# Re-placement of the staged first-layer weight tiles in the shared SBUF arena for the later super-blocks, with their slot rotation and load schedule

A Trainium2 kernel in Tile, reviewed for correctness before it was run.

## The reference

~~~python
import numpy as np
from scipy.special import erf
def setup_inputs():
    batch, m, k, h, n = 16, 512, 768, 3072, 768
    return {
        "x": np.random.randn(batch, m, k).astype(np.float32),
        "w1": np.random.randn(k, h).astype(np.float32),
        "b1": np.random.randn(h).astype(np.float32),
        "w2": np.random.randn(h, n).astype(np.float32),
    }
def reference(x: np.ndarray, w1: np.ndarray, b1: np.ndarray,
              w2: np.ndarray) -> np.ndarray:
    y = np.matmul(x, w1) + b1
    y = 0.5 * y * (1.0 + erf(y / np.sqrt(2.0)))
    return np.matmul(y, w2).astype(np.float32)
import numpy as _np_drawn
_drawn = setup_inputs
def setup_inputs():
    _np_drawn.random.seed(137043012)
    return _drawn()
~~~

## The kernel before

This version produced NaN or inf:

~~~text
NonfiniteError: the PE array's copy of I-3393's weights has 239 nan elements, 1.458740234375%
~~~

Parts that the change does not touch are left out, as marked.

~~~python
from contextlib import ExitStack
import concourse.bass as bass
import concourse.tile as tile
from concourse import bass_utils, mybir
from concourse._compat import with_exitstack
from concourse.masks import make_identity
FP32 = mybir.dt.float32
F16 = mybir.dt.float16
P = 128
ADD = mybir.AluOpType.add
SUB = mybir.AluOpType.subtract
GELU = mybir.ActivationFunctionType.Gelu
PSUM = bass.MemoryType.PSUM
B11, B21, T1, B22, T3, T2, T4 = range(7)
RAW = {B11: (0, 0), T1: (0, 1), B21: (1, 0), B22: (1, 1)}
@with_exitstack
def kernel_body(
    ctx: ExitStack,
    tc: tile.TileContext,
    x: bass.AP,
    w1: bass.AP,
    b1: bass.AP,
    w2: bass.AP,
    out: bass.AP,
):
    nc = tc.nc
    B, M, K = x.shape
    H = w1.shape[1]
    N = w2.shape[1]
    R = B * M
    SB = 1024
    RH = SB // 2
    nsb = R // SB
    KQ = K // P // 2
    NH = H // P // 2
    N2 = N // 2
    NU = RH // P
    xr = x.rearrange("b (s p) k -> p (b s) k", p=P)
    orr = out.rearrange("b (s p) n -> p (b s) n", p=P)
    w1r = w1.rearrange("(kc p) c -> p kc c", p=P)
    w2r = w2.rearrange("(hc s p) n -> p s hc n", s=2, p=P)
    NQ = NH // 2
    N4 = N2 // 2
    FQ = 2 * N4
    wp = ctx.enter_context(tc.tile_pool(name="wp", bufs=1))
    pp = ctx.enter_context(tc.tile_pool(name="pp", bufs=1, space=PSUM))
    dp = ctx.enter_context(tc.tile_pool(name="dp", bufs=1, space=bass.MemoryType.DRAM))
    w1s = [dp.tile([P, 7 * KQ * P], F16, name=f"w1s{n}") for n in range(NH)]
    w2s = {(p, q): dp.tile([P, NQ, N4], F16, name=f"w2s{p}{q}")
           for p in range(1, 8) for q in range(1, 8)}
    ONE = 2
    WB = NQ * N4
    SBUFS = NH * RH
    LB = NQ * 2 * P
    RING = 10
    PAR = 2 * RH * N2 // P
    GR = 4 * NH * RH
    XT_N, XS_N = 4 * KQ * RH, 3 * KQ * RH
    WT_N = 7 * KQ * P
    W2_N = 2 * NH * N4
    GS_N = NH * P
    o_pw = 2 * GR
    o_wt = o_pw + 3 * 1024
    o_tmp = o_wt + 3 * WT_N
    o_x0 = o_tmp + 8 * RH
    o_x1 = o_x0 + W2_N + 2 * GS_N + W2_N
    o_w2 = o_x1 + XT_N + XS_N
    o_ring = o_wt + 2 * WT_N
    o_sum = o_ring + RING * WB
    o_lev = o_sum + 2 * SBUFS
    o_par = o_lev + 8 * LB
    assert XT_N + XS_N <= o_x1 - o_x0 and 2 * GS_N + PAR <= XT_N and W2_N <= XS_N
    assert 2 * XT_N + XS_N + 2 * WT_N + 3 * K <= GR
    arena = wp.tile([P, max(o_w2 + 4 * W2_N, o_par + 4 * PAR)], F16, name="arena")
    def cut(off, n, pattern=None, **dims):
        ap = arena[:, off:off + n]
        return ap.rearrange(pattern, **dims) if pattern else ap
    def halves(off):
        return [cut(off + h * (GR // 2), GR // 2, "p (c a r) -> p c a r", c=NH, a=2)
                for h in range(2)]
    Gs = [halves(0), halves(GR)]
    def g_of(sb):
        return Gs[min(sb, 1)]
    def xt_at(off):
        return cut(off, XT_N, "p (a c r) -> p a c r", a=2, c=2 * KQ)
    def xs_at(off):
        return [cut(off + k * (XS_N // 3), XS_N // 3, "p (c r) -> p c r", c=KQ)
                for k in range(3)]
    XTs = {0: xt_at(o_x0), 1: xt_at(o_x1)}
    XSs = {0: xs_at(o_x0 + XT_N), 1: xs_at(o_x1 + XT_N)}
    for sb in range(2, nsb):
        XTs[sb] = xt_at(sb % 2 * XT_N)
        XSs[sb] = xs_at(2 * XT_N)
    def wt_at(off):
        return cut(off, WT_N)
    def w1_raw(wt):
        return wt[:, 0:4 * KQ * P].rearrange("p (k c) -> p k c", c=2 * P)
    def w1_op(wt, slot):
        raw = wt[:, 0:4 * KQ * P].rearrange("p (a k b c) -> p a b k c", a=2, k=KQ, b=2)
        if slot in RAW:
            return raw[:, RAW[slot][0], RAW[slot][1]]
        return wt[:, slot * KQ * P:(slot + 1) * KQ * P].rearrange("p (k c) -> p k c", c=P)
    o_wt2 = 2 * XT_N + XS_N
    wt_own = [wt_at(o_wt + k * WT_N) for k in range(3)]
    W2P = 2 * W2_N
    o_far = [o_w2 + W2P, o_w2 + W2P + WT_N, o_w2 + W2P + 2 * WT_N, o_w2 + W2P - WT_N]
    slots = dict(enumerate([wt_at(o_wt + k * WT_N) for k in range(3)] + [wt_at(o) for o in o_far]))
    slots.update({7: slots[0], 8: slots[1], 9: slots[2], 10: slots[3], 11: slots[4]})
    wt_late = [wt_at(o_wt2), wt_at(o_wt2 + WT_N)] + wt_own[:2]
    wt_far = [wt_at(o_lev + k * WT_N) for k in range(4)]
    xh_late = [cut(o_wt2 + 2 * WT_N + k * K, K) for k in range(3)]
    pws = [cut(o_pw + k * 1024, 1024).bitcast(FP32) for k in range(3)]
    ring = [cut(o_ring + k * WB, WB, "p (c n) -> p c n", c=NQ) for k in range(RING)]
    GA, GB = [cut(o_sum + k * SBUFS, SBUFS, "p (c r) -> p c r", c=NH) for k in range(2)]
    lev = [[cut(o_lev + (4 * b + k) * LB, LB, "p (c r) -> p c r", c=NQ) for k in range(4)]
           for b in range(2)]
    lev0 = [cut(o_par + PAR + k * LB, LB, "p (c r) -> p c r", c=NQ) for k in range(4)]
    par = [cut(o_par + k * PAR, PAR).bitcast(FP32).rearrange(
        "p (r t h n) -> p r t h n", r=2, t=2, h=2) for k in range(4)]
    def tmp_at(off):
        return cut(off, 4 * RH).bitcast(FP32).rearrange("p (a r) -> p a r", a=2)
    tmps = [tmp_at(o_par + 3 * k * PAR) for k in range(2)]
    tmps0 = [tmp_at(o_lev + 4 * k * RH) for k in range(2)]
    tmps1 = [tmp_at(o_tmp + 4 * k * RH) for k in range(2)]
    o_stage = o_wt + 2 * WT_N
    stage = [cut(o_stage + k * WB, WB, "p (c n) -> p c n", c=NQ)
             for k in range((o_x0 - o_stage) // WB)]
    w2rows = [cut(o_w2 + k * W2P, W2P, "p (c n) -> p c n", c=NH) for k in range(2)]
    w2v = {}
    for k, pair in enumerate(((B11, T3), (B21, B22))):
        for m, slot in enumerate(pair):
            w2v[slot] = w2rows[k][:, :, m * N2:(m + 1) * N2].rearrange("p c (h n) -> p h c n", h=2)
    for slot, off in ((T2, o_x0), (T1, o_x0 + W2_N + 2 * GS_N), (T4, o_x1 + XT_N)):
        w2v[slot] = cut(off, W2_N, "p (h c n) -> p h c n", h=2, c=NH)
    GS = [cut(o, GS_N, "p (c r) -> p c r", c=NH)
          for o in (o_x0 + W2_N, o_x0 + W2_N + GS_N, o_x1, o_x1 + GS_N)]
    osbs = [cut(o, PAR).bitcast(FP32).rearrange("p (a n) -> p a n", a=2)
            for o in (o_wt, o_x1 + 2 * GS_N)]
    par1, par4 = [cut(o, PAR).bitcast(FP32).rearrange("p (r t h n) -> p r t h n", r=2, t=2, h=2)
                  for o in (o_wt, o_x1 + 2 * GS_N)]
    par11 = cut(o_w2, W2P).bitcast(FP32).rearrange("p (c n) -> p c n", c=NH)[:, 0:8, 0:N4].rearrange(
        "p (r t h) n -> p r t h n", r=2, t=2)
    osbs1 = [cut(XT_N + k * PAR, PAR).bitcast(FP32).rearrange("p (a n) -> p a n", a=2)
             for k in range(2)]
    def lev_strip(c, r):
        return [Gs[0][k // 2][:, c:c + NQ, k % 2, r:r + 2 * P] for k in range(4)]
    b1t = wp.tile([P, 2 * NH], FP32, name="b1t")
    ident = wp.tile([P, P], F16, name="ident")
    bX = [pp.tile([P, 512], FP32, name=f"bX{k}") for k in range(2)]
    bY = [pp.tile([P, 512], FP32, name=f"bY{k}") for k in range(2)]
    bZ = pp.tile([P, 512], FP32, name="bZ")
    bW = pp.tile([P, 512], FP32, name="bW")
    bT = [pp.tile([P, 2 * KQ, P], F16, name=f"bT{k}") for k in range(2)]
    with tc.manual_schedule():
        soon, queue, late, slow = [], [], [], []
        def tt(o, a, b, op):
            nc.vector.tensor_tensor(out=o, in0=a, in1=b, op=op)
        def later(n, f, q=None):
            (queue if q is None else q).append((70 + n * 0.52, f))
        def sums(ns):
            for q in (soon, queue):
                while q and ns >= q[0][0] * 0.6:
                    ns -= q[0][0]
                    q.pop(0)[1]()
        def flush(q):
            while q:
                q.pop(0)[1]()
        wts = {}
        def hi_of(n):
            sb, k = divmod(n, NH)
            return k if sb < ONE else k // 2 + NQ * (k % 2)
        def load_wt(n):
            hi = hi_of(n)
            if n >= NH:
                k = n % NH
                wts[n] = wt_far[k - 4] if 4 <= k < 8 else wt_late[k % 4]
                nc.sync.dma_start(out=wts[n], in_=w1s[hi][:])
                return
            wts[n] = slots[n]
            nc.gpsimd.dma_start(out=w1_raw(wts[n]), in_=w1r[:, :, 2 * hi * P:2 * (hi + 1) * P])
        def keep(n):
            nc.sync.dma_start(out=w1s[hi_of(n)][:], in_=wts[n])
        def prep_wt(n):
            o = {s: w1_op(wts[n], s) for s in range(7)}
            for d, a, b in ((T3, B22, T1), (T1, T1, B11), (T2, B22, T1), (T4, B21, T2)):
                later(KQ * P, lambda d=d, a=a, b=b: tt(o[d], o[a], o[b], SUB), soon)
        def load_w2(k, c0, c1):
            nc.gpsimd.dma_start(out=w2rows[k][:, c0:c1, :], in_=w2r[:, k, c0:c1, :])
        W2C = 3
        def prep_w2(d, c, q):
            a, b = {T1: (T3, B11), T2: (B22, T1), T3: (B22, T3), T4: (B21, T2)}[d]
            o = [w2v[s][:, :, c:c + W2C, :] for s in (d, a, b)]
            later(2 * W2C * N4, lambda: tt(*o, SUB), q)
        SLOT = {1: B11, 2: B21, 3: B22, 4: T4, 5: T1, 6: T2, 7: T3}
        staged = [0]
        puts, raws = [], []
        def quarters(p):
            w = w2v[SLOT[p]]
            return w[:, 0, 0:NQ, :], w[:, 1, 0:NQ, :], w[:, 0, NQ:NH, :], w[:, 1, NQ:NH, :]
        def split_w2(p, t=None, q=None):
            b11, b12, b21, b22 = quarters(p)
            def put(q, src):
                nc.sync.dma_start(out=w2s[p, q][:], in_=src)
            if t is None:
                t = {n: stage[(staged[0] + k) % len(stage)] for k, n in enumerate((7, 5, 6, 4))}
                staged[0] += 4
            for n, a, b in ((7, b22, b12), (5, b12, b11), (6, b22, t[5]), (4, b21, t[6])):
                def f(n=n, a=a, b=b):
                    tt(t[n], a, b, SUB)
                    puts.append(lambda: put(n, t[n]))
                later(WB, f, slow if q is None else q)
            return t
        def raw_w2(p):
            b11, _, b21, b22 = quarters(p)
            for n, b in ((1, b11), (2, b21), (3, b22)):
                raws.append(lambda p=p, n=n, b=b: nc.sync.dma_start(out=w2s[p, n][:], in_=b))
        ORDER = (1, 6, 2, 7, 5, 4, 3)
        w2_order = [(ORDER[0], q) for q in (1, 2, 5, 6)]
        for i in range(1, 8):
            for d, q in ((0, 1), (1, 7), (0, 5), (1, 3), (0, 6), (1, 4), (0, 2)):
                if 0 <= i - d < 7:
                    w2_order.append((ORDER[i - d], q))
        w2_at = {pq: n for n, pq in enumerate(w2_order)}
        def ring_of(sb, n):
            return ring[((sb - ONE) * 49 + n) % RING]
        def load_ring(sb, n):
            if n < 49 and sb < nsb:
                nc.sync.dma_start(out=ring_of(sb, n), in_=w2s[w2_order[n]][:])
        xhs = {}
        def xh_of(sb, t):
            if sb < ONE:
                return cut(sb * GR + GR // 2 + t * K, K)
            return xh_late[t % 3]
        def load_x(sb, t):
            xhs[t] = xh_of(sb, t)
            nc.gpsimd.dma_start(out=xhs[t], in_=xr[:, sb * 8 + t, :])
        def xT_of(sb, t):
            return XTs[sb][:, t // NU, :, (t % NU) * P:(t % NU + 1) * P]
        def transpose_dma(sb, t):
            nc.sync.dma_start_transpose(out=xT_of(sb, t), in_=xhs[t])
        def copy_halves(out, in_):
            for c in (slice(0, KQ), slice(KQ, 2 * KQ)):
                nc.scalar.copy(out=out[:, c, :], in_=in_[:, c, :])
        def transpose_pe(sb, t, copy=nc.scalar.copy):
            for kc in range(2 * KQ):
                nc.tensor.transpose(out=bT[t % 2][:, kc, :], in_=xhs[t][:, kc * P:(kc + 1) * P],
                                    identity=ident[:])
            copy(out=xT_of(sb, t), in_=bT[t % 2][:])
        def blocks(sb):
            XT = XTs[sb]
            return [XT[:, a, c:c + KQ, :] for a in range(2) for c in (0, KQ)]
        def x_sums(sb, q, r=slice(0, RH), ks=range(4)):
            A11, A12, A21, A22 = [a[:, :, r] for a in blocks(sb)]
            S1, S2, S4 = [a[:, :, r] for a in XSs[sb]]
            n = KQ * len(range(RH)[r])
            ops = ((S1, A21, A22, ADD), (S2, S1, A11, SUB), (A21, A11, A21, SUB), (S4, A12, S2, SUB))
            for k in ks:
                later(n, lambda k=k: tt(*ops[k]), q)
        def g_sum(k, U, c0=0, c1=NH, q=None):
            G1, G2 = g_of(U // NU)
            r = slice(U % NU * P, (U % NU + 1) * P)
            g11, g21 = G1[:, c0:c1, 0, r], G1[:, c0:c1, 1, r]
            g12, g22 = G2[:, c0:c1, 0, r], G2[:, c0:c1, 1, r]
            s = [t[:, c0:c1, :] for t in GS]
            a, b, op = ((g21, g22, ADD), (s[0], g11, SUB), (g11, g21, SUB), (g12, s[1], SUB))[k]
            later((c1 - c0) * P, lambda: tt(s[k], a, b, op), q)
        G1, G2 = Gs[1]
        OPERAND = {1: G1[:, :, 0, :], 2: G2[:, :, 0, :], 3: GB, 4: G2[:, :, 1, :],
                   5: GA, 6: GB, 7: G1[:, :, 1, :]}
        def half_sums(c, ks=(0, 1, 2)):
            g11, g21, g22 = G1[:, c, 0, :], G1[:, c, 1, :], G2[:, c, 1, :]
            n = len(range(NH)[c]) * RH
            for k in ks:
                o, a, b, op = ((GA[:, c, :], g21, g22, ADD), (GB[:, c, :], GA[:, c, :], g11, SUB),
                               (g21, g11, g21, SUB))[k]
                later(n, lambda o=o, a=a, b=b, op=op: tt(o, a, b, op))
        def s4_sum(r, h):
            c, rr = slice(h * NQ, (h + 1) * NQ), slice(r * 2 * P, (r + 1) * 2 * P)
            later(NQ * 2 * P, lambda: tt(GB[:, c, rr], G2[:, c, 0, rr], GB[:, c, rr], SUB))
        def lev_of(i):
            return lev[(i - 1) % 2] if i else lev0
        def lev_sums(i, c0=0, c1=NQ, ks=(0, 1, 2, 3), q=None, p=None, levs=None):
            A = OPERAND[ORDER[i] if p is None else p]
            a11, a12 = A[:, c0:c1, 0:2 * P], A[:, NQ + c0:NQ + c1, 0:2 * P]
            a21, a22 = A[:, c0:c1, 2 * P:RH], A[:, NQ + c0:NQ + c1, 2 * P:RH]
            s = [t[:, c0:c1, :] for t in (lev_of(i) if levs is None else levs)]
            for k in ks:
                a, b, op = ((a21, a22, ADD), (s[0], a11, SUB), (a11, a21, SUB),
                            (a12, s[1], SUB))[k]
                later((c1 - c0) * 2 * P, lambda k=k, a=a, b=b, op=op: tt(s[k], a, b, op), q)
        class Unit1:
            F = RH
            C = KQ
            def __init__(self, g, sb, k):
                self.g, self.sb, self.k = g, sb, k
                self.hi = hi_of(sb * NH + k)
                self.wt = wts[k if sb < ONE else sb * NH + k]
                self.G = g_of(sb)
                self.XS = XSs[sb]
            def mm(self, p, dst, first, c0, c1):
# ... lines 301 to 303 left out
                for c in range(c0, c1):
                    nc.tensor.matmul(out=dst[:, 0:RH], lhsT=w1_op(self.wt, slot)[:, c, :],
                                     rhs=a[:, c, :], start=first and c == 0,
                                     stop=c == self.C - 1, skip_group_check=True)
            def alloc(self):
                self.tmp = (tmps1 if self.sb < ONE else
                            tmps0 if self.sb > ONE and self.k < 4 else tmps)[self.g % 2]
            def c12(self):
                return self.tmp[:, 0, :]
# ... lines 313 to 318 left out
            def left_done(self, row, bank):
                hi = self.hi
                nc.scalar.activation(out=self.G[0][:, hi, row, :], in_=bank[:, 0:RH], func=GELU,
                                     bias=b1t[:, 2 * hi:2 * hi + 1])
        class Unit2:
            F = N2
            C = NH
            def __init__(self, g, sb, u):
                self.g, self.sb, self.u = g, sb, u
                self.lean = sb > 0
                self.o = (osbs1 if self.lean else osbs)[u % 2]
            def mm(self, p, dst, first, c0, c1):
                if self.lean and p in (1, 2, 4):
# ... lines 332 to 350 left out
            def right_done(self):
                c0 = N2 if self.lean else 0
                nc.sync.dma_start(out=orr[:, self.sb * 8 + self.u, c0:N], in_=self.o[:, 0, c0:N])
            def left_done(self, row, bank):
                if self.lean and row == 0:
                    return
                if self.lean:
                    tt(self.o[:, 1, 0:N2], bank[:, 0:N2], self.rows(par4), ADD)
                else:
                    nc.scalar.copy(out=self.o[:, row, 0:N2], in_=bank[:, 0:N2])
                if row == 1:
# ... lines 362 to 364 left out
        class Unit3:
            F = FQ
            C = 2 * NQ
            def __init__(self, g, sb, i):
# ... lines 369 to 371 left out
                add, dst = {1: (None, 0), 6: (0, 1), 2: (0, 0), 7: (1, 2), 5: (None, 3),
                            3: (1, 1), 4: (2, 0)}[self.p]
                self.add = None if add is None else par[add]
                self.dst = par[dst]
                self.alloc = lambda: None
            def mm(self, q, dst, first, c0, c1, ts=(0, 1)):
                A = OPERAND[self.p]
# ... lines 379 to 409 left out
            def store(self, r):
                bottom, right = {2: (0, 0), 3: (0, 1), 4: (1, 0), 5: (1, 1)}[self.p]
                s0 = self.sb * 8 + bottom * NU + 2 * r
                eng = nc.sync if self.sb + 1 == nsb and self.p != 2 else nc.gpsimd
                eng.dma_start(out=orr[:, s0:s0 + 2, right * N2:(right + 1) * N2],
                              in_=self.dst[:, r].rearrange("p t h n -> p t (h n)"))
# ... lines 416 to 422 left out
            def left_done(self, row, bank):
                o = self.quarter(self.dst, row, 0)
                if self.add is None:
                    nc.scalar.copy(out=o, in_=self.bank(bank))
                else:
                    nc.vector.tensor_tensor(out=o, in0=self.bank(bank),
                                            in1=self.quarter(self.add, row, 0), op=ADD)
# ... lines 430 to 442 left out
        class UnitH(Unit3):
            def __init__(self, g, sb, m):
# ... lines 445 to 447 left out
                self.w.update({1: b11, 2: b21, 3: b22})
                self.add = par1 if self.p == 2 else None
                self.dst = {1: par1, 4: par4, 2: par11}[self.p]
                self.alloc = lambda: None
# ... lines 452 to 470 left out
        HYBRID = (1, 4, 2)
# ... lines 472 to 482 left out
        def add_c22(u):
            w = u.pw[0]
            if isinstance(u, Unit3):
                nc.vector.tensor_tensor(out=u.c22(), in0=u.bank(bY[u.g % 2]), in1=u.bank(w), op=ADD)
            else:
                nc.vector.tensor_tensor(out=u.c22(), in0=bY[u.g % 2][:, 0:u.F],
                                        in1=w[:, 0:u.F], op=ADD)
# ... lines 490 to 504 left out
        def p3(u):
            u.mm(3, bZ, False, 0, u.C)
            w = u.pw[1]
            if isinstance(u, Unit3):
                nc.vector.tensor_tensor(out=u.c12(), in0=u.bank(bZ), in1=u.bank(w), op=ADD)
                if u.ends:
                    u.store(0)
            else:
                nc.vector.tensor_tensor(out=u.c12(), in0=bZ[:, 0:u.F], in1=w[:, 0:u.F], op=ADD)
        def p4(u):
# ... lines 515 to 519 left out
        def p6(u):
# ... lines 521 to 525 left out
            elif on_act:
                nc.scalar.copy(out=bZ[:, 0:u.F], in_=bY[u.g % 2][:, 0:u.F])
            else:
                nc.vector.tensor_copy(out=bZ[:, 0:u.F], in_=bY[u.g % 2][:, 0:u.F])
        def p2(u):
# ... lines 531 to 580 left out
        idf = cut(GR + 8 * K + 8 * KQ * P + 2 * P, 2 * P).bitcast(FP32)
        assert 8 * K + 8 * KQ * P + 4 * P <= GR // 2
        for t in range(4):
            nc.sync.dma_start(out=xf[:, t, :], in_=xr[:, t, :])
        wts[0] = slots[0]
        for half in range(2):
            r = slice(half * KQ, (half + 1) * KQ)
# ... lines 588 to 605 left out
        for t in range(4):
            xhs[t] = xh_of(0, t)
            nc.vector.tensor_copy(out=xhs[t], in_=xf[:, t, :])
            transpose_pe(0, t, copy_halves if t == 3 else nc.scalar.copy)
            if t == 0:
                nc.tensor.transpose(out=bW[:, 0:2 * NH], in_=bf, identity=idf[0:2 * NH, 0:2 * NH])
                nc.scalar.copy(out=b1t[:], in_=bW[:, 0:2 * NH])
            spin(2)
        for r, c in ((slice(0, KQ), slice(0, P)), (slice(0, KQ), slice(P, 2 * P)),
                     (slice(KQ, 2 * KQ), slice(0, 2 * P))):
            nc.vector.tensor_copy(out=w1_raw(wts[0])[:, r, c], in_=wf[:, r, c])
        banks = {(0, 0): (bX[0], bY[0]), (1, 0): (bX[1], bY[1]),
                 (0, 1): (bW, bZ), (1, 1): (bX[1], bY[1])}
        def plain(n, row, side, half, r=slice(0, RH)):
            slot = ((B11, T1), (B21, B22))[half][side]
            for c in range(KQ):
                nc.tensor.matmul(out=banks[n, row][side][:, r], lhsT=w1_op(wts[n], slot)[:, c, :],
                                 rhs=blocks(0)[2 * row + half][:, c, r],
                                 start=half == 0 and c == 0 and r.start == 0,
                                 stop=half == 1 and c == KQ - 1, skip_group_check=True)
        def plain_done(n, row, side):
            nc.scalar.activation(out=Gs[0][side][:, n, row, :], in_=banks[n, row][side][:, 0:RH],
                                 func=GELU, bias=b1t[:, 2 * n + side:2 * n + side + 1])
        top, bottom = slice(0, 2 * P), slice(2 * P, RH)
        for half in range(2):
            for side in range(2):
# ... lines 632 to 647 left out
        plain(0, 1, 1, 1, top)
        for side in range(2):
            for half in range(2):
                plain(1, 1, side, half, top)
        x_sums(0, soon, top, (0, 1))
        x_sums(0, soon, bottom, (0, 1))
        flush(soon)
        for side in range(2):
            for half in range(2):
                plain(0, 1, side, half, bottom)
            plain_done(0, 1, side)
        plain(1, 1, 0, 0, bottom)
        plain(1, 1, 0, 1, bottom)
        plain_done(1, 1, 0)
        plain(1, 1, 1, 0, bottom)
        prep_wt(2)
        last = [soon.pop()]
        for k in (2, 3):
            for r in (top, bottom):
                x_sums(0, soon, r, (k,))
        flush(soon)
        soon += last
        seq = ([(0, k) for k in range(7)] +
               [(1, 0), (1, 1), (1, 2), (0, 7), (1, 3), (0, 8), (1, 4), (0, 9), (1, 6), (0, 10), (0, 11),
                (1, 5), (1, 10), (1, 11), (1, 7), (1, 8), (1, 9)])
        at = {u: n for n, u in enumerate(seq)}
        over = {7: 0, 8: 1, 9: 2, 10: 3, 11: 4}
        def load_next_x(sb, ts):
            for t in ts:
                load_x(sb, t)
        w2_at_pos = {8: (0, 0, 2), 9: (0, 2, 4), 11: (0, 4, 6), 13: (0, 6, 8),
                     at[1, 6] + 1: (0, 8, 10), at[1, 6] + 2: (0, 10, 12),
                     at[1, 5] + 1: (1, 7, 12), at[1, 10] + 1: (1, 0, 3), at[1, 11] + 1: (1, 3, 7)}
        def loads_a(pos):
            if pos == 0:
                load_wt(4)
                load_next_x(1, (0, 4, 1, 5))
                load_wt(5)
                load_next_x(1, (2, 6, 3, 7))
                load_wt(6)
            for n in range(7, NH):
                if pos == at[1, over[n]] + 1:
                    load_wt(n)
            if pos in w2_at_pos:
                load_w2(*w2_at_pos[pos])
        X1_PE = (3, 7)
        def transposes_a(pos):
            for t in (pos - 1, pos + 3):
                if t not in X1_PE:
                    transpose_dma(1, t)
        def fill_a(pos, slot):
            if pos == 2 and slot == 1:
                plain(1, 1, 1, 1, bottom)
                plain_done(1, 1, 1)
            if pos == at[1, 0] - 2 and slot in (2, 5):
                transpose_pe(1, X1_PE[slot // 3])
            if slot == (1 if pos < at[1, 0] else 4) and pos + 1 < len(seq) and seq[pos + 1][0] == 0:
                prep_wt(seq[pos + 1][1])
            if slot == 4:
                if pos in (3, 6):
                    prep_wt(pos // 6)
                for m, c in ((21, 9), (22, 0), (23, 3), (23, 6)):
                    if pos == m:
                        prep_w2(T2, c, queue)
                        prep_w2(T3, c, late if m == 23 else queue)
                if pos == 23:
                    for c in range(0, NH, W2C):
                        prep_w2(T4, c, late)
            if slot == 1:
                if pos in (at[1, 0] - 2, at[1, 0] - 1):
                    h = pos - at[1, 0] + 2
                    x_sums(1, soon, slice(h * RH // 2, (h + 1) * RH // 2))
                if pos == at[0, NH - 1] + 2:
                    for c in range(0, NH, W2C):
                        prep_w2(T1, c, queue)
                    for k in (0, 1):
                        g_sum(k, 0)
            if pos > at[0, NH - 1]:
                if slot in (1, 4):
                    sums((0, 1100, 0, 0, 1500)[slot])
            elif slot in (1, 2, 4, 5):
                sums((0, 600, 300, 0, 600, 300)[slot])
            if slot == 5:
                loads_a(pos)
                if pos < 5:
                    transposes_a(pos)
                for n in {at[1, 0]: (0, 2, 3, 4, 6, 5), at[1, 1]: (1,)}.get(
                        pos, seq[pos][1:] if pos > at[1, 6] and seq[pos][0] and seq[pos][1] > 6 else ()):
                    keep(n)
            if slot == 6:
                flush(soon)
        def fill_mm1(sb, k, slot):
            n = sb * NH + k
            if sb > ONE and k in (0, 1) and slot == 2:
                units3[5].c22_sum(k)
            if slot == 1:
                if k in (6, 10):
                    lev_sums(0, *((0, 3) if k == 6 else (3, 5)), q=soon)
                elif k >= 3 and k % 2 == 1:
                    m = (k - 3) // 2
                    half_sums(slice(m, m + NQ + 1, NQ), (0, 1, 2) if m < 4 else (0, 1))
                    if k == 9:
                        lev_sums(1, 0, 3)
                        lev_sums(2, 0, 3)
                sums(500)
            if slot == 4:
                sums(1500)
            if slot == 5:
                sums(500)
            if slot == 3 and sb + 1 < nsb:
                if 1 <= k < 9:
                    load_x(sb + 1, k - 1)
                if 3 <= k < 11:
                    transpose_dma(sb + 1, k - 3)
            if slot == 5:
                for m in {0: (3, 4), 1: (5, 6, 8), 2: (7, 9), 3: (10,), 4: (11,)}.get(k, ()):
                    if sb * NH + m not in wts:
                        load_wt(sb * NH + m)
                if k >= 3:
                    for m in range(2 * (k - 3), min(2 * (k - 2), RING)):
                        load_ring(sb, m)
            if slot == 6:
                flush(soon)
        def drain(slot):
            while puts:
                puts.pop(0)()
            if slot > 1:
                for f in raws[:2]:
                    f()
                del raws[:2]
        def fill_mm2_one(sb, U, slot):
            if slot == 1:
                flush(queue)
                g_sum(2, U, q=soon)
                if U == 0:
                    g_sum(3, U, q=soon)
                flush(soon)
                if U == 0:
                    for p in (1, 2, 3, 5, 6, 7, 4):
                        raw_w2(p)
                    for p in (5, 6, 7, 3):
                        split_w2(p)
                    hyb_w[1] = split_w2(1)
            drain(slot)
            if slot == 2:
                soon.extend(late)
                late.clear()
                if U + 1 < NU:
                    g_sum(0, U + 1, q=soon)
            if slot == 3 and U > 0:
                g_sum(3, U, q=soon)
            if slot == 4 and U + 1 < NU:
                g_sum(1, U + 1, q=soon)
            if U + 1 == NU and slot == 2:
                lev_sums(None, p=HYBRID[0], levs=hyb_lev[0])
            if slot > 1:
                sums(1200)
            if slow and (U and slot > 1 or slot > 4):
                slow.pop(0)[1]()
                if slow and slot == 6:
                    slow.pop(0)[1]()
            if slot == 6 and U + 1 == NU:
                flush(slow)
                flush(queue)
        def fill_hyb(sb, m, slot):
            drain(slot)
            if m == 0 and slot == 1:
                o = (o_x0 + W2_N, o_x0 + W2_N + WB, o_wt + PAR, o_wt + PAR + WB)
                hyb_w[4] = split_w2(4, dict(zip((5, 6, 7, 4), map(wb_at, o))), queue)
                lev_sums(None, p=HYBRID[1], levs=hyb_lev[1])
            if m == 1 and slot == 1:
                lev_sums(None, p=HYBRID[2], levs=hyb_lev[2])
                o = (o_x1, o_x1 + WB)
                hyb_w[2] = split_w2(2, dict(zip((5, 6, 7, 4), [wb_at(k) for k in o] +
                                                [stage[staged[0] % len(stage)], hyb_w[1][7]])), queue)
            if m == 2 and slot == 2:
                for k in (0, 1):
                    g_sum(k, NU)
            if slot > 0:
                sums(1200)
            if slot == 6:
                flush(queue)
                if m == 2:
                    load_next_x(2, range(3))
        def fill_lean(sb, k, slot):
            U = NU + k
            drain(slot)
            if slot == 1:
                flush(queue)
                g_sum(2, U, q=soon)
                flush(soon)
            if slot == 2 and k + 1 < NU:
                g_sum(0, U + 1, q=soon)
            if slot == 3:
                g_sum(3, U, q=soon)
            if slot == 4 and k + 1 < NU:
                g_sum(1, U + 1, q=soon)
            if slot > 1:
                sums(1200)
            if k == 0 and slot == 6:
                for t in range(3):
                    transpose_dma(2, t)
                load_next_x(2, range(3, 6))
            if k == 1 and slot == 2:
                for n in range(2):
                    load_wt(2 * NH + n)
            if k == 1 and slot == 4:
                for t in range(3, 6):
                    transpose_dma(2, t)
                load_next_x(2, range(6, 8))
            if k == 2 and slot == 4:
                for t in range(6, 8):
                    transpose_dma(2, t)
            if k == 3 and slot == 4:
                x_sums(2, soon)
            if k == 3 and slot == 5:
                for n in (2, 3):
                    load_wt(2 * NH + n)
            if slot == 6 and k == NU - 1:
                flush(soon)
                flush(queue)
                drain(slot)
        def fill_mm2_two(sb, k, slot):
            if k == 0:
                if slot == 1:
                    lev_sums(0, NQ - 1, NQ, (0, 1), soon)
                    flush(soon)
                    lev_sums(0, NQ - 1, NQ, (2, 3), soon)
                    half_sums(slice(NQ - 1, NQ), (0, 1))
                    lev_sums(1, 3, NQ - 1)
                if slot == 6:
# ... lines 879 to 918 left out
        for g, (kind, sb, k) in enumerate(units):
# ... lines 920 to 925 left out
            if g < len(seq):
                period(cur, prev, lambda slot: fill_a(g, slot))
            else:
                f = {Unit1: fill_mm1, Unit2: fill_lean if sb else fill_mm2_one, UnitH: fill_hyb,
                     Unit3: fill_mm2_two}[kind]
                period(cur, prev, lambda slot: f(sb, k, slot))
            prev = cur
        period(None, prev, lambda slot: None)
_INS = ['x', 'w1', 'b1', 'w2']
_OUTS = [((16, 512, 768), 'float32')]
def kernel(**inputs):
# ... lines 937 to 943 left out
    for name in _INS:
# ... lines 945 to 948 left out
        args.append(nc.dram_tensor(f"in_{name}_dram", a.shape, _mybir.dt.from_np(a.dtype), kind="ExternalInput").ap())
    for i, (shape, dtype) in enumerate(_OUTS):
        dt = _mybir.dt.from_np(_np.dtype(dtype))
        args.append(nc.dram_tensor(f"out_{i}_dram", shape, dt, kind="ExternalOutput").ap())
# ... lines 953 to 958 left out
~~~

## The change

The change keeps the prefetched w1 tiles of super-blocks 2 and later away from the fp32 scratch `tmps0`, which shares the `o_lev` area. The far tiles shrink from four to three and start 8 * RH elements in, behind the scratch, with an assert that they still fit. The remaining nine tiles of a super-block rotate through the four `wt_late` slots. The index is shifted by one per super-block so that each tile reuses the slot freed longest ago, and the load table is re-timed to match.

~~~diff
--- before.py
+++ after.py
@@ -106,9 +106,10 @@
     o_far = [o_w2 + W2P, o_w2 + W2P + WT_N, o_w2 + W2P + 2 * WT_N, o_w2 + W2P - WT_N]
     slots = dict(enumerate([wt_at(o_wt + k * WT_N) for k in range(3)] + [wt_at(o) for o in o_far]))
     slots.update({7: slots[0], 8: slots[1], 9: slots[2], 10: slots[3], 11: slots[4]})
     wt_late = [wt_at(o_wt2), wt_at(o_wt2 + WT_N)] + wt_own[:2]
-    wt_far = [wt_at(o_lev + k * WT_N) for k in range(4)]
+    wt_far = [wt_at(o_lev + 8 * RH + k * WT_N) for k in range(3)]
+    assert 8 * RH + 3 * WT_N <= 8 * LB
     xh_late = [cut(o_wt2 + 2 * WT_N + k * K, K) for k in range(3)]
     pws = [cut(o_pw + k * 1024, 1024).bitcast(FP32) for k in range(3)]
     ring = [cut(o_ring + k * WB, WB, "p (c n) -> p c n", c=NQ) for k in range(RING)]
     GA, GB = [cut(o_sum + k * SBUFS, SBUFS, "p (c r) -> p c r", c=NH) for k in range(2)]
@@ -171,10 +172,10 @@
             return k if sb < ONE else k // 2 + NQ * (k % 2)
         def load_wt(n):
             hi = hi_of(n)
             if n >= NH:
-                k = n % NH
-                wts[n] = wt_far[k - 4] if 4 <= k < 8 else wt_late[k % 4]
+                sb, k = divmod(n, NH)
+                wts[n] = wt_far[k - 4] if 4 <= k < 7 else wt_late[(sb + k - 7 * (k > 6)) % 4]
                 nc.sync.dma_start(out=wts[n], in_=w1s[hi][:])
                 return
             wts[n] = slots[n]
             nc.gpsimd.dma_start(out=w1_raw(wts[n]), in_=w1r[:, :, 2 * hi * P:2 * (hi + 1) * P])
@@ -759,9 +760,9 @@
                     load_x(sb + 1, k - 1)
                 if 3 <= k < 11:
                     transpose_dma(sb + 1, k - 3)
             if slot == 5:
-                for m in {0: (3, 4), 1: (5, 6, 8), 2: (7, 9), 3: (10,), 4: (11,)}.get(k, ()):
+                for m in {0: (3, 4), 1: (5, 6, 7), 2: (8,), 3: (9,), 4: (10,), 8: (11,)}.get(k, ()):
                     if sb * NH + m not in wts:
                         load_wt(sb * NH + m)
                 if k >= 3:
                     for m in range(2 * (k - 3), min(2 * (k - 2), RING)):
~~~

## The check

The check is the build for the chip, then a run in the instruction-level simulator with its race detector on. The run must end, and the outputs must be finite and agree with the reference within bounds. The ways it can end:

A. it passes
B. a data race: two accesses to the same memory (SBUF, PSUM or DRAM) that nothing orders, a PSUM bank conflict among them
C. a semaphore race: a wait that different increments can meet, or an increment or clear that is not ordered with a wait and can change what the wait sees
D. deadlock or hang: instructions wait on each other for ever, whether the build finds the cycle, the simulator stops, or the run times out
E. NaN or inf turns up in an output or on the way
F. wrong values: finite, but they differ from the reference by more than the check allows
G. a read of memory that was never written or still holds another tile's data, or an access out of bounds
H. the build refuses the kernel: no space, an operand or instruction that the hardware rules do not allow, or a check of the builder such as low-precision accumulation
I. the chip stops the program with an error

## The review, before the run

Sizes in F16 elements: RH=512, KQ=3, NH=12, NQ=6, WT_N=2688, LB=1536, PAR=3072, GR=24576. Offsets: o_wt=52224, o_ring=57600, o_sum=69120, o_lev=81408, o_par=93696.

**Old fault.** `tmps0` covers o_lev+0..4096 and is used for `sb > ONE and k < 4`. The old `wt_far[0]` and `wt_far[1]` covered o_lev+0..5376 and were loaded during k=0 and k=1. fp32 scratch therefore landed on F16 weights, which matches the NaN share in the report. The new tiles cover o_lev+4096..12160, inside 8*LB=12288, so this is closed.

**Far tiles against `lev`.**
- `wt_far[0]` overlaps lev[0][2], lev[0][3] and the start of lev[1][0]. It is loaded at k=0, slot 5, late in the period that follows the last Unit3. The tail of that unit should be traced by then, though `period` is not shown.
- The next writers, `lev_sums(1, 0, 3)` and `lev_sums(2, 0, 3)`, are queued at k=9. Units 4 to 6 have finished by then.

**Rotation within one super-block.**
- k=7 takes the slot of k=0 and loads in period 1.
- k=8, 9 and 10 take the slots of k=1, 2 and 3 and load one period after those units.
- k=11 takes the slot of k=7 and loads in period 8.
- Every load is traced at slot 5 of the period after the old owner's, the same distance as before.

**Rotation across super-blocks.** Next k=0, 1, 2, 3 take the slots of the previous k=8, 9, 10, 11. All are free. Twelve tiles are still loaded once each, under `if sb * NH + m not in wts`.

**First use of the rotation (least trusted).** `wt_late` is `[wt_at(o_wt2), wt_at(o_wt2 + WT_N)] + wt_own[:2]`. The index is now `(sb + k - 7 * (k > 6)) % 4`, and the first super-block to reach it is sb=2, not 0.
- n=24 gives (2+0)%4=2, which is `wt_own[0]`, 52224..54912.
- n=25 gives 3, which is `wt_own[1]`, 54912..57600.
- n=26 and n=27 give 0 and 1, the dead `Gs[0]` region.

The old `k % 4` gave the opposite assignment. `fill_lean` is unchanged: it loads n=24 and 25 at `k == 1 and slot == 2`, and n=26 and 27 at `k == 3 and slot == 5`.

During the lean phase o_wt holds `par1`: `par1, par4 = [cut(o, PAR)... for o in (o_wt, o_x1 + 2 * GS_N)]`, so 52224..55296. UnitH writes product 1 there (`self.dst = {1: par1, 4: par4, 2: par11}`). The lean Unit2 treats `p in (1, 2, 4)` specially, and its `left_done` adds `self.rows(par4)`. In this Winograd scheme product 1 enters C12, C21 and C22, so each lean unit must read its rows of `par1`. The exact read is in omitted lines. The separate `osbs1` and the old late loading of `wt_own` both agree with `par1` staying live until unit 3.

Rows of unit u lie at o_wt+768u. The n=24 load covers units 0 to 2 and half of unit 3. The n=25 load covers the rest of unit 3. Units 2 and 3 read after the load is traced, and unit 1 may as well.

**How it shows.** Every access is a cut of one `arena` tile. The load therefore waits for earlier readers, and later readers wait for the load: no race, no cycle, no stale-tile or unwritten read. The readers see pairs of F16 weights as fp32. An F16 near 1 in the high half reads as about 2^-7, and one in [4,8) reads as 2^9 to 2^17. No finite F16 yields fp32 exponent 255, so nothing becomes NaN or inf. The true P1 has a standard deviation near 770 and the output near 1100, so parts of batches 2 and 3 are far out.

**Checked safe.**
- Arena size: unchanged at 105984 F16, 207 KiB. The Trainium skill's SBUF page gives about 208 KiB usable.
- Operand shapes and dtypes: unchanged.
- PSUM banks and matmul start flags: untouched.
- DRAM `w1s` is written by `keep` before these loads and tracked.

Chances: A 7%, B 2%, C 1%, D 2%, E 4%, F 81%, G 2%, H 1%, I 0%.

Forecast: F

## The result

The version gave wrong values.

~~~text
output 0 (16, 512, 768): relative error 2.082e-01 (under 2e-2 is asked for); farthest at (3, 398, 404): -99009.359375 for 70.6800765991211
~~~

## The repair

A later version passed the same check. Against the failing version:

~~~diff
--- before.py
+++ after.py
@@ -168,19 +168,19 @@
                 q.pop(0)[1]()
         wts = {}
         def hi_of(n):
             sb, k = divmod(n, NH)
             return k if sb < ONE else k // 2 + NQ * (k % 2)
         def load_wt(n):
             hi = hi_of(n)
             if n >= NH:
                 sb, k = divmod(n, NH)
-                wts[n] = wt_far[k - 4] if 4 <= k < 7 else wt_late[(sb + k - 7 * (k > 6)) % 4]
+                wts[n] = wt_far[k - 4] if 4 <= k < 7 else wt_late[(sb + 2 + k - 7 * (k > 6)) % 4]
                 nc.sync.dma_start(out=wts[n], in_=w1s[hi][:])
                 return
             wts[n] = slots[n]
             nc.gpsimd.dma_start(out=w1_raw(wts[n]), in_=w1r[:, :, 2 * hi * P:2 * (hi + 1) * P])
         def keep(n):
             nc.sync.dma_start(out=w1s[hi_of(n)][:], in_=wts[n])
         def prep_wt(n):
             o = {s: w1_op(wts[n], s) for s in range(7)}
             for d, a, b in ((T3, B22, T1), (T1, T1, B11), (T2, B22, T1), (T4, B21, T2)):
~~~

## Why

**The fault.** The slot for the later w1 tiles is `wt_late[(sb + k - 7 * (k > 6)) % 4]`, with `wt_late = [wt_at(o_wt2), wt_at(o_wt2 + WT_N)] + wt_own[:2]`. The first super-block to reach it is sb=2.

| tile | index | slot |
|---|---|---|
| n=24 (k=0) | (2+0)%4 = 2 | `wt_own[0]`, arena 52224..54912 |
| n=25 (k=1) | 3 | `wt_own[1]`, 54912..57600 |
| n=26, 27 (k=2, 3) | 0, 1 | the two slots from `o_wt2` |

The old `k % 4` gave 0, 1, 2, 3.

`fill_lean` still loads n=24 and n=25 at `k == 1 and slot == 2`, and n=26 and n=27 at `k == 3 and slot == 5`. That order suits a rotation that begins with the `o_wt2` slots. During the lean units of super-block 1, `o_wt` holds `par1`, 3072 elements at 52224..55296, the saved product 1. Unit u owns `o_wt` + 768u. The two early loads overwrite `par1` before the later lean units have used it.

**From there to the message.** Batch 3, row 398 is flat row 1934, which is super-block 1, offset 910. That is 398 rows into the bottom half, so unit 3, partition 14. Column 404 is column 20 of the right half.

In `par1` this is fp32 word 3*384 + 20 = 1172 of its partition, F16 elements 2344 and 2345 of the slot now given to n=24. Those lie in 2304..2688, slot 6 of the weight tile, T4.

T4 is B21 - B22 + B12 - B11, a sum of four unit normals with standard deviation 2. A little-endian fp32 word takes its sign and exponent from the second F16. The bits 0xC7C1 read as about -7.75 in F16, and as -98816 to -99328 at the top of an fp32 word. The remaining terms of the output are of the order of a thousand, so a T4 entry near -7.75 accounts for -99009.359375.

The place also fits. T4 holds the widest values of the tile and covers exactly the first 192 columns of unit 3. No finite F16 in the upper half makes an fp32 NaN or inf, so the fault ends as wrong numbers. Later readers are ordered after the load, so nothing is reported as a race.

**The repair.** It changes one line: `wt_late[(sb + 2 + k - 7 * (k > 6)) % 4]`. At sb=2 the indices for k=0..3 become 0, 1, 2, 3. The early loads go to `o_wt2`, and the first of the later w1 loads into `wt_own` comes at unit 3, slot 5, as before the change.

A constant added to every index leaves all the distances in the rotation as they were. k=7 still reuses the slot of k=0, k=11 that of k=7, and the next super-block's k=0..3 those of k=8..11. This is a cure: the live bytes are no longer overwritten. The repaired version passed.

**Not part of this fault.** The three `wt_far` tiles moved by 8 * RH, the assert, and the new load table in `fill_mm1` all stay in the passing version.

**Not settled.** The lines where the lean units read `par1` are left out, so whether unit 1 is damaged along with units 2 and 3 is not shown. The F16 value -7.75 is computed back from the message, not read from a run.

## On a chip

It would very likely do the same harm on a chip: the load into `wt_own` is placed before the last reads of `par1`, so an ordered execution gives those reads weight bytes in place of partial products. This rests on the code and on the simulator's wrong values; no chip run is shown.

## The review in hindsight

The review named the fault and the letter. The deciding step was to evaluate the new index at its real first super-block: "the first super-block to reach it is sb=2, not 0", then "n=24 gives (2+0)%4=2, which is `wt_own[0]`". It next looked up what else lived at 52224 at that time, and found `par1`, and it noticed that `fill_lean` had not changed with the rotation.

It also chose rightly between F, E and G. It worked out that finite F16 pairs read as fp32 stay finite, with magnitudes from 2^9 to 2^17 when the high half is in [4,8), and the reported -99009 lies in that range. The prediction of damage in batches 2 and 3 holds for the farthest element, which is in batch 3.

The read of `par1` by the lean units was inferred from `osbs1`, from the Winograd scheme and from the old load order, because the lines were left out. The review said so.

It could have gone one step further. T4 is the widest of the seven operands and falls in unit 3's rows, so that place could have been named in advance as the likeliest for the worst element.

## What to carry to other kernels

When a slot index gains a term such as the super-block number, evaluate it at the first value that really reaches the line, not at zero. For every slot whose owner changes, list what other views of the same bytes are live when the load is issued, including load sites the change does not touch. A rotation can be consistent within itself and still start at the wrong slot. An overwrite inside one arena tile that is properly ordered raises no race, and F16 data read as fp32 may show up only as large finite errors.
